# A change to a kernel

A Trainium2 kernel in raw Bass. Each change is traced through the code before it is run; then its result is given, and at the end why.

## The inputs

From the reference program:

~~~python
D_MODEL = 1024
BATCH = 1
SEQ = 512
DEPTH = 1
CHUNK = 64
D_MIX = D_MODEL
HEAD_DIM = 64
D_RWKV = D_MIX // 2
D_SB = D_MIX - D_RWKV
H_RWKV = D_RWKV // HEAD_DIM
H_SB = D_SB // HEAD_DIM
DECAY_LORA = 64
ICLR_LORA = 64
GATE_LORA = 128
VRES_LORA = 32
C_RWKV = 3 * D_RWKV + DECAY_LORA + ICLR_LORA + GATE_LORA
C_IN = C_RWKV + 3 * D_SB
SB_BLOCK = 128
N_EXPERTS = 32
TOP_K = 4
D_FF_EXPERT = D_MODEL
SWIGLU_ALPHA = 1.702
SWIGLU_LIMIT = 7.0
MOE_BLOCK = 128
NORM_EPS = 1e-6
GN_EPS = 1e-5 * HEAD_DIM
L2_EPS = 1e-12
CONV_WIDTH_A = D_MODEL // 2
CONV_K = 3
N_HEADS = 8
N_KV_GROUPS = 2
HEADS_PER_GROUP = N_HEADS // N_KV_GROUPS
ATTN_WIDTH = N_HEADS * HEAD_DIM
KV_WIDTH = N_KV_GROUPS * HEAD_DIM
CMP_BLOCK = 32
CMP_STRIDE = 16
SEL_BLOCK = 64
N_SEL = 16
WINDOW = 512
Q_BLOCK = 128
N_NSA_BRANCH = 3
ROPE_THETA = 10000.0
D_FF = 2816
N_MERGE = 2
EPS = 1e-6
NEG = -1e30
FORCE = 1e9
IN_COLS = sum(SPLIT_SIZES)
_drawn_inputs = setup_inputs
def setup_inputs(seed=0):
    out = dict(first_inputs(seed))
    for name, value in second_inputs(seed + 1).items():
        if name != "x":
            out[name + "_2"] = value
    return out
def setup_inputs(seed=0):
    import zlib
    import numpy as np
    out = dict(_drawn_inputs(seed))
    spreads = {}
    factors = {'norm1_g': 4.444,
     'decay_up': 2.854,
     'iclr_a0': 3.349,
     'k_k': 15.176,
     'lnx_w': 29.619,
     'lnx_b': 28.436,
     'q_norm_g': 6.024,
     'k_norm_g': 8.0,
     'sb_out_g': 18.217,
     'router_b': 15.018,
     'exp_b1': 8.0,
     'exp_b2': 25.41,
     'norm1_g_2': 3.165,
     'q_norm_g_2': 34.812,
     'k_norm_g_2': 34.208,
     'cmp_k_pe_2': 23.743,
     'cmp_v_pe_2': 33.072,
     'norm2_g_2': 15.36,
     'ffn_conv_b_2': 22.551,
     'norm2_g': 4.672}
    for name, (base, spread) in spreads.items():
        noise = np.random.default_rng([zlib.crc32(name.encode()), seed]).standard_normal(out[name].shape)
        drawn = base * np.exp(spread * noise) if base else spread * noise
        out[name] = jnp.asarray(drawn.astype(out[name].dtype))
    for name, factor in factors.items():
        out[name] = (out[name] * factor).astype(out[name].dtype)
    return out
~~~

## The kernel

This version passes the check below. Parts that the changes do not touch are left out, as marked.

~~~python
from contextlib import ExitStack
import numpy as np
import concourse.bass as bass
from concourse import mybir
ALU = mybir.AluOpType
ACT = mybir.ActivationFunctionType
AX = mybir.AxisListType
F32 = mybir.dt.float32
I32 = mybir.dt.int32
U32 = mybir.dt.uint32
BF16 = mybir.dt.bfloat16
P = 128
T = 512
D = 1024
KD = D // P
NT = T // P
HD = 64
NH = 8
EXPERTS = 32
TOP_K = 4
# ... lines 21 to 27 left out
TURN = float(2 * np.pi)
TURN_PARTS = (6.28125, float(np.float32(0.0019350051879882812)), float(np.float32(2 * np.pi - 6.28125 - 0.0019350051879882812)))
ROUNDER = 1.5 * 2.0 ** 23
PI_LOW = 3.1415925
DECAY_K = float(np.exp(-0.5))
# ... lines 33 to 36 left out
MAX_CHUNK = 4096
SLOTS = 6
QT4 = 4
SG = 32
GROUPS = 3
CAP = GROUPS * SG
MAX_PASS = -(-T // CAP)
# ... lines 44 to 59 left out
def constants():
# ... lines 61 to 64 left out
    row, col = i[:, None], i[None, :]
    put("ident", row == col)
    put("head_ones", row // HD == col // HD)
    put("ones", 1.0)
    put("neg_tri", -1.0 * (row >= col))
    put("neg_ones", -1.0)
    put("strict", row < col)
    put("incl", row <= col)
    put("incl_too", row <= col)
    put("sb_mask", np.where(row < col, 0.0, NEG))
    r64, c64 = row % HD, i[None, :HD]
# ... lines 76 to 80 left out
    put("hsel", np.concatenate([2 * n + row // HD == i[None, :16] for n in range(HEAD_TILES)], 1))
    put("iota", col)
    put("causal", np.where(col <= row, 0.0, NEG))
    end = np.arange(32) * CMP_STRIDE + CMP_BLOCK - 1
    ok = np.stack([end[None, :] <= (row + P * q) for q in range(4)], 1)
# ... lines 86 to 89 left out
    put("token", QT4 * np.concatenate([np.concatenate([i[:, None], np.full((P, 1), t * P)], 1) for t in range(NT)], 1))
    put("quarter", row // SG)
# ... lines 92 to 149 left out
    before = [[("gu", KF - 5, 3)] * 2, [("gu", KF - 3, 3)] * 2, [("fd", 0, 7), ("fd", 0, 3)], [("fd", 1, 7), ("fd", 1, 3)]]
# ... lines 151 to 156 left out
def loop_fills():
    ends, total = [], 0
    for key in LOOP_FILLS:
        total += 4 if key[0] == "mg" else KD
        ends.append(total)
    out, done = [], 0
    for p in range(PAIRS):
        done += loop_steps(p)
        out.append([k for k, e in zip(LOOP_FILLS, ends) if done - loop_steps(p) < e <= done])
    assert done == total
    return out
def program(nc, a, out):
# ... lines 169 to 205 left out
    with ExitStack() as ctx:
        def sb(name, shape, dt=F32):
            return ctx.enter_context(nc.sbuf_tensor(name, shape, dt))
        def sem(name):
            return ctx.enter_context(nc.semaphore(name))
        ring = sb("ring", [P, SLOTS * MAX_CHUNK])
# ... lines 212 to 215 left out
        arena = sb("arena", [P, 32 * T])
# ... lines 217 to 220 left out
        small = sb("small", [P, 132])
# ... lines 222 to 228 left out
        def A(i, n=1):
            return arena[:, i * T:(i + n) * T]
        def R(i, n=1):
# ... lines 232 to 236 left out
        tables_in, x_in, up_in = (sem(n) for n in ("tables_in", "x_in", "up_in"))
        slot_in = [sem(f"slot_in{s}") for s in range(SLOTS)]
        wo_in, moe_in = sem("wo_in"), sem("moe_in")
        ada_used = sem("ada_used")
        evac = [sem(f"evac{i}") for i in range(8)]
        filled = sem("filled")
        sq_ready, ss_done, rs_ready, h_ready = (sem(n) for n in ("sq_ready", "ss_done", "rs_ready", "h_ready"))
        tables_act, tables_dve, mod_mm, z_scaled = (sem(n) for n in ("tables_act", "tables_dve", "mod_mm", "z_scaled"))
        gates_lo, kk0_ready, kk2_ready, rk_ready, mid_ready, exp_ready = (sem(n) for n in (
            "gates_lo", "kk0_ready", "kk2_ready", "rk_ready", "mid_ready", "exp_ready"))
        prep_done = sem("prep_done")
        t1_mm, t1_sb, xn_mm, x_sb, xt_mm, xt_sb = (sem(n) for n in ("t1_mm", "t1_sb", "xn_mm", "x_sb", "xt_mm", "xt_sb"))
        inv_mm, inv_sb, am_mm, am_sb, y_sb, inverse_ready = (sem(n) for n in (
            "inv_mm", "inv_sb", "am_mm", "am_sb", "y_sb", "inverse_ready"))
        w_mm, w_sb, u_mm, u_sb, y_mm, s_mm, s_sb = (sem(n) for n in (
            "w_mm", "w_sb", "u_mm", "u_sb", "y_mm", "s_mm", "s_sb"))
        var_ready, std_ready, yn_ready = sem("var_ready"), sem("std_ready"), sem("yn_ready")
        mix_ready = sem("mix_ready")
        qk2_ready, qkn_ready = sem("qk2_ready"), sem("qkn_ready")
        l_mm, ln_ready, sp_ready, r_mm, r_masked, wt_ready, o_mm, o_sb = (sem(n) for n in (
            "l_mm", "ln_ready", "sp_ready", "r_mm", "r_masked", "wt_ready", "o_mm", "o_sb"))
        on_ready = sem("on_ready")
        dve_chain, act_chain = sem("dve_chain"), sem("act_chain")
        top_ready, eg_ready, route_ready, npass_ready = (sem(n) for n in (
            "top_ready", "eg_ready", "route_ready", "npass_ready"))
        w1_in = [sem(f"w1_in{k}") for k in range(KD)]
        w2_in = [sem(f"w2_in{q}") for q in range(QT4)]
        h2_out, rows_in, y_out, idx_used, y_free = (sem(n) for n in ("h2_out", "rows_in", "y_out", "idx_used", "y_free"))
        b1_in, w1_free, w2_free = (sem(n) for n in ("b1_in", "w1_free", "w2_free"))
        oh_ready, idx_mm, idx_f, idx_sb, gx_sb, glu_ready, lin_ready, sig_ready, act_ready = (sem(n) for n in (
            "oh_ready", "idx_mm", "idx_f", "idx_sb", "gx_sb", "glu_ready", "lin_ready", "sig_ready", "act_ready"))
# ... lines 268 to 275 stand in the diff
        cw_in = sem("cw_in")
        x2_ready, sums_ready = sem("x2_ready"), sem("sums_ready")
        scaled_ready = sem("scaled_ready")
        x2_tile, sq2_ready = sem("x2_tile"), sem("sq2_ready")
        qn_sq, qn_rt, q_ready, k_ready, kc_sq, kc_rt, kc_ready = (sem(n) for n in (
            "qn_sq", "qn_rt", "q_ready", "k_ready", "kc_sq", "kc_rt", "kc_ready"))
        cs_ready, cp_exp, cp_ready, co_mm, co_sb = (sem(n) for n in ("cs_ready", "cp_exp", "cp_ready", "co_mm", "co_sb"))
        s2_mm, mx_ready, p_ready, pt_mm, pt_sb, o2_mm, yb_ready = (sem(n) for n in (
            "s2_mm", "mx_ready", "p_ready", "pt_mm", "pt_sb", "o2_mm", "yb_ready"))
        hid_mm, hid_sb, kvc_mm = (sem(n) for n in ("hid_mm", "hid_sb", "kvc_mm"))
        mg_ready, conv_ready, silu_ready, out_sent = (sem(n) for n in ("mg_ready", "conv_ready", "silu_ready", "out_sent"))
# ... lines 287 to 304 left out
        hflat = hT[:, :, :].rearrange("p k t -> p (k t)")
# ... lines 306 to 312 left out
        LOW = [packed(hflat[:, g * T:(g + 1) * T]) for g in range(NT)]
        L21 = [packed(hflat[:, (4 + g) * T:(5 + g) * T]) for g in range(NT)]
# ... lines 315 to 318 left out
        am_first = hflat[:, 0:6 * T].rearrange("p (h n) -> p h n", h=NH)
        am_second = [x.rearrange("p (h n) -> p h n", h=4) for x in (A(28, 3), A(0, 3))]
        AM = lambda k, h: am_first[:, h, :] if k % 2 == 0 else am_second[h // 4][:, h % 4, :]
        W_sb = hflat[:, 6 * T:7 * T]
        U_sb = hflat[:, 7 * T:8 * T]
# ... lines 324 to 329 left out
        mids = small[:, 0:16].rearrange("p (c k) -> p c k", c=4)
        nmids = small[:, 16:32].rearrange("p (c k) -> p c k", c=4)
        emid = small[:, 32:48].rearrange("p (c k) -> p c k", c=4)
        dec = small[:, 48:64].rearrange("p (c k) -> p c k", c=4)
        omka = small[:, 64:68]
        omu = small[:, 68:68 + NZ]
        cond = small[:, 84:92]
        sigc = small[:, 92:100]
# ... lines 338 to 344 stand in the diff
        XG = A(2, 2)[:, 0:KD * CAP].rearrange("p (k s) -> p k s", k=KD)
        wide = lambda i: A(i, 2)[:, 0:GROUPS * 256].rearrange("p (s n) -> p s n", s=GROUPS)
        G = wide(4)
        SGM = wide(6)
        LIN = wide(8)
        aT2 = A(10, 2)[:, 0:GROUPS * 256]
        aT2k = aT2.rearrange("p (s t c i) -> p s t c i", s=GROUPS, t=QT4, c=2)
        GT = G.rearrange("p s (t r c) -> p (s t) c r", t=QT4, c=2)
        Y = wide(12)
        OH = A(22)[:, 0:256].bitcast(BF16)[:, 0:NT * P].rearrange("p (t s) -> p t s", t=NT)
        OH_ID = A(22)[:, 256:320].bitcast(BF16)[:, 0:NT * 2 * GROUPS].rearrange("p (t g i) -> p t g i", t=NT, g=GROUPS)
        SLOT_GROUP = A(23)[:, 0:136].rearrange("p (t e) -> p t e", t=NT)
        SLOT_IN = A(23)[:, 136:272].rearrange("p (t e) -> p t e", t=NT)
        hid_psum = psum[:, 0:GROUPS * T].rearrange("p (s i n) -> p s i n", s=GROUPS, i=2)
        token = small[:, 4:4 + NT].bitcast(BF16).rearrange("p (t i) -> p t i", t=NT)
        picks = A(27).rearrange("p (i e) -> p i e", e=EXPERTS)
        GATE_T = A(26)[0:EXPERTS, :]
        B1_ROWS = hflat[:, 0:T]
# ... lines 363 to 369 stand in the diff
        SEL = route[:, 128:256].rearrange("p (t e) -> p t e", t=NT)
        GATE = route[:, 256:384].rearrange("p (t e) -> p t e", t=NT)
        GTMP = route[:, 384:416]
        POS = route[:, 416:416 + 4 * 34].rearrange("p (t e) -> p t e", t=NT)
        TOPV = route[:, 552:584].rearrange("p (t e) -> p t e", t=NT)
        TOPF = route[:, 584:616].rearrange("p (t e) -> p t e", t=NT)
        TOPG = route[:, 616:632].rearrange("p (t e) -> p t e", t=NT)
# ... lines 377 to 383 stand in the diff
        slot_token = small[:, 8:8 + GROUPS].bitcast(U32)
        slot_f = small[:, 0:GROUPS]
        choice_at = small[:, 48:64]
# ... lines 387 to 392 stand in the diff
        q_tok = A(0, 4).rearrange("p (t n) -> p t n", t=NT)
        kv_tok = A(4, 4).rearrange("p (t n) -> p t n", t=NT)
        kv_pe = [[A(8), A(30)], [A(9), A(31)]]
        QT = A(10, 4).rearrange("p (c t) -> p c t", c=4)
        KselT, KwinT = A(14), A(15)
        yaT = A(16, 4).rearrange("p (c t) -> p c t", c=4)
# ... lines 399 to 440 left out
        place2, total = {}, [16 * sum(v == s for v in slot_of.values()) for s in range(SLOTS)]
        last_in = {}
        before = {}
        for n, (name, reader) in enumerate(chunks2):
# ... lines 445 to 449 left out
            total[s] += 16 * (2 if name == "kc" or name[0] == "fi" else 1)
            place2[name] = (s, total[s])
        for name, reader in down_loads():
            s = (4, 1)[name[1] % 2] + name[2]
            before[name] = reader
            total[s] += 16
            place2[name] = (s, total[s])
# ... lines 457 to 459 left out
        room = [hflat.rearrange("p (k t) -> p k t", t=HALF), A(KF, 10).rearrange("p (k t) -> p k t", t=HALF)]
# ... lines 461 to 521 left out
        def _(sp):
# ... lines 523 to 531 left out
            for (kind, i), s, after in loads:
                if after is not None and kind == "ada" and s == 2 or kind == "win" and type(after) is int:
                    sp.wait_ge(ada_used, after + 1)
                elif after is not None:
# ... lines 536 to 539 left out
                dst = ring[:, s * MAX_CHUNK:s * MAX_CHUNK + KD * width].rearrange("p (k n) -> p k n", k=KD)
                sp.dma_start(dst, src).then_inc(slot_in[s], 16)
# ... lines 542 to 559 left out
            sp.sem_inc(w1_free, QT4 * KD)
            sp.sem_inc(w2_free, QT4 * KD)
            def load_w1(it, e):
                for k in range(KD):
                    sp.wait_ge(w1_free, it * (QT4 * KD) + QT4 * (k + 1))
                    sp.dma_start(w1_slot(k), w1_d[bass.ds(e, 1), k].rearrange("o p n -> p (o n)")).then_inc(w1_in[k], 16)
            def load_w2(it, e):
                for q in range(QT4):
                    sp.wait_ge(w2_free, it * (QT4 * KD) + QT4 * (2 * q + 2))
                    sp.dma_start(w2_pair(q), w2_d[bass.ds(e, 1), q].rearrange("o p n -> p (o n)")).then_inc(w2_in[q], 16)
# ... lines 570 to 574 left out
            passes = sp.value_load(n_pass[0:1, 0:1], min_val=1, max_val=MAX_PASS)
            last = sp.value_load(n_pass[0:1, 1:2], min_val=EXPERTS - 1, max_val=MAX_PASS * EXPERTS - 1)
            load_w1(1, 1)
            with sp.Fori(0, last - 1) as i:
                load_w1(i + 2, (i + 2) % EXPERTS)
                load_w2(i + 1, (i + 1) % EXPERTS)
            load_w2(last, EXPERTS - 1)
            w_in2 = a["w_in_2"][0].rearrange("(k p) n -> p k n", p=P)
            w_fi = a["w_ffn_in_2"][0].rearrange("(k p) n -> p k n", p=P)
            w_fo = a["w_ffn_out_2"][0].rearrange("(k p) n -> p k n", p=P)
# ... lines 585 to 592 stand in the diff
                got = slot_in[place2[name][0]]
                if name == "q2":
                    sp.dma_start(slot2(name, KD, 512), w_in2[:, :, Q2:Q2 + 512]).then_inc(got, 16)
                elif name == "kv2":
                    sp.dma_start(slot2(name, KD, 512), w_in2[:, :, KV2:KV2 + 512]).then_inc(got, 16)
                elif name == "kc":
                    sp.dma_start(slot2(name, KD, 280)[:, :, 0:256], w_in2[:, :, KC:KC + 256]).then_inc(got, 16)
# ... lines 600 to 603 left out
                elif name in ("wa", "wb"):
                    sp.dma_start(slot2(name, 4, D), w_a if name == "wa" else w_b).then_inc(got, 16)
# ... lines 606 to 608 left out
                elif name[0] == "w_o":
                    sp.dma_start(slot2(name, 4, D), w_o[:, 4 * name[1]:4 * name[1] + 4, :]).then_inc(got, 16)
# ... lines 611 to 626 left out
                tile_evacuated(sp, ("fd", q, 2))
                sp.dma_start(o[:, 2 * q, :], xT[:, 2 * q, :]).then_inc(out_sent, 16)
            sp.wait_ge(out_sent, 16 * KD)
        @block.gpsimd
        def _(pool):
            pool.sem_inc(idx_used, 1)
            pool.sem_inc(y_free, 1)
# ... lines 634 to 639 stand in the diff
                pool.sem_inc(pool_turn, 1)
                for g in range(GROUPS):
                    pool.indirect_dma_start(XR[:, g, :], None, h2_quarters, bass.IndirectOffsetOnAxis(ap=slot_token[:, g:g + 1], axis=0))\
# ... lines 643 to 653 stand in the diff
            y_rows = y_d.rearrange("(e s i) n -> e s i n", s=GROUPS, i=SG)
# ... lines 655 to 674 stand in the diff
                src = a[name][0].rearrange("(i d) n -> d i n", d=HD)
                for g in range(2):
                    pool.dma_start(cmp_w1[j][g * HD:(g + 1) * HD, :, :], src).then_inc(cw_in, 16)
            for j, name in enumerate(("cmp_k_w2_2", "cmp_v_w2_2")):
                pool.dma_start(cmp_w2[j * HD:(j + 1) * HD, :], a[name][0]).then_inc(cw_in, 16)
        @block.scalar
        def _(act):
# ... lines 682 to 692 left out
            def root(stage):
                if stage != 2:
                    act.wait_ge(ss_done, (1, 2, None, 3)[stage])
                act.activation(rstd, bank[SS_BANK[stage]][:, :], ACT.Sqrt, scale=1.0 / D, bias=eps(0)).then_inc(rs_ready, 1)
# ... lines 697 to 752 left out
            act.activation(small[:, 32:48], small[:, 0:16], ACT.Exp, scale=-1.0).then_inc(exp_ready, 1)
# ... lines 754 to 846 left out
            for t in range(NT):
                for i in range(2):
                    take(("ht", t, i), h2_split[:, t, 4 * i:4 * i + 4], ACT.Copy,
                         bank[plan.bank(("ht", t, i))][:, :].rearrange("p (k q r) -> p k q r", k=4, q=QT4))
# ... lines 851 to 860 left out
            passes = act.value_load(n_pass[0:1, 0:1], min_val=1, max_val=MAX_PASS)
            def load_b1(e):
                rows = a["exp_b1"][0][bass.ds(e, 1), :].rearrange("o (m q x) -> o q m x", q=QT4, x=64)
                for q in range(QT4):
                    act.dma_start(B1_ROWS[q * SG:q * SG + 1].rearrange("p (m x) -> p m x", x=64), rows[:, q]).then_inc(b1_in, 16)
# ... lines 866 to 869 left out
            with act.Fori(0, passes) as j:
                load_b1(0)
                with act.Fori(0, EXPERTS - 1) as e:
# ... lines 873 to 879 left out
                act.wait_ge(mix_mm, j * (NT + KD) + (NT + KD))
# ... lines 881 to 981 left out
            def keep(m, n, dst, reader):
# ... lines 983 to 985 left out
                take(key, dst, ACT.Copy, bank[plan.bank(key)][:, 0:HALF])
# ... lines 987 to 1009 left out
        def _(dve):
# ... lines 1011 to 1023 left out
            def row(name):
# ... lines 1025 to 1029 left out
            def conv(dst, src, w, bias, signal=None):
                if bias is None:
                    link(dve.tensor_scalar(dst, src, w[2], None, ALU.mult))
                else:
                    link(dve.tensor_scalar(dst, src, w[2], bias, ALU.mult, ALU.add))
                link(dve.scalar_tensor_tensor(out=dst[:, 1:T], in0=src[:, 0:T - 1], scalar=w[1], in1=dst[:, 1:T], op0=ALU.mult, op1=ALU.add))
                ins = dve.scalar_tensor_tensor(out=dst[:, 2:T], in0=src[:, 0:T - 2], scalar=w[0], in1=dst[:, 2:T], op0=ALU.mult, op1=ALU.add)
                if signal is None:
# ... lines 1038 to 1040 left out
            def add_product(m, n, dst, kept):
# ... lines 1042 to 1045 left out
                dve.tensor_tensor(dst, kept[0], bank[b][:, 0:HALF], ALU.add).then_inc(evac[b], 1)
# ... lines 1047 to 1093 left out
            link(dve.tensor_copy(small[:, 120:124], u_pos[:, :]))
            ang, turns = trig[:, 128:256], trig[:, 256:384]
            for t in range(NT):
                ins = dve.tensor_scalar(ang[:, t * 32:(t + 1) * 32], const("inv_freq"), small[:, 120 + t:121 + t], None, ALU.mult)
# ... lines 1098 to 1221 left out
            dve.sem_inc(qkn_ready, HEAD_TILES)
# ... lines 1223 to 1284 left out
            def take_step(step):
                if step is None:
# ... lines 1287 to 1383 left out
            for t in range(NT):
                b = plan.bank(("lg", t))
                dve.wait_ge(filled, plan.at["lg", t] + 1)
                link_evac(dve.tensor_tensor(LG[:, t, :], bank[b][:, 0:EXPERTS], row("router_b"), ALU.add), ("lg", t))
# ... lines 1388 to 1390 left out
            dve.tensor_tensor(TOPG, TOPV[:, :, 0:TOP_K], TOPV[:, :, 0:1].to_broadcast([P, NT, TOP_K]), ALU.subtract).then_inc(top_ready, 1)
# ... lines 1392 to 1394 left out
            link(dve.tensor_copy(TOPF, top_idx[:, :, :]))
            every = const("expert")[:, None, :].to_broadcast([P, NT, EXPERTS])
            for r in range(TOP_K):
                ins = dve.tensor_tensor(PICK[r], every, TOPF[:, :, r:r + 1].to_broadcast([P, NT, EXPERTS]), ALU.is_equal)
            link(ins)
            dve.tensor_tensor(SEL, PICK[0], PICK[1], ALU.add)
            link(dve.tensor_tensor(GATE, PICK[2], PICK[3], ALU.add))
            link(dve.tensor_tensor(SEL, SEL, GATE, ALU.add))
# ... lines 1403 to 1406 left out
            link(dve.tensor_tensor(TOPG, TOPG, GSUM[:, :, None].to_broadcast([P, NT, TOP_K]), ALU.mult))
            for r in range(TOP_K):
                ins = dve.tensor_tensor(PICK[r], PICK[r], TOPG[:, :, r:r + 1].to_broadcast([P, NT, EXPERTS]), ALU.mult)
            link(ins)
            dve.tensor_tensor(GATE, PICK[0], PICK[1], ALU.add)
            link(dve.tensor_tensor(PICK[2], PICK[2], PICK[3], ALU.add))
            link_to(dve.tensor_tensor(GATE, GATE, PICK[2], ALU.add), route_ready)
            for t in range(NT):
                b = plan.bank(("pos", t))
                dve.wait_ge(filled, plan.at["pos", t] + 1)
                link_evac(dve.scalar_tensor_tensor(out=POS[:, t, 0:EXPERTS], in0=bank[b][:, 0:EXPERTS], scalar=1.0, in1=SEL[:, t, :],
                                                   op0=ALU.add, op1=ALU.mult), ("pos", t))
            link(dve.tensor_scalar(POS[:, :, 0:EXPERTS], POS[:, :, 0:EXPERTS], -1.0, None, ALU.add))
            link(dve.memset(POS[:, :, EXPERTS:EXPERTS + 2], -1.0))
# ... lines 1421 to 1423 left out
            link(dve.tensor_scalar(NPF[:, 1:2], NPF[:, 0:1], CAP + 0.5, 1.0, ALU.is_gt, ALU.add))
            for n in range(2, MAX_PASS):
                link(dve.scalar_tensor_tensor(out=NPF[:, 1:2], in0=NPF[:, 0:1], scalar=n * CAP + 0.5, in1=NPF[:, 1:2],
                                              op0=ALU.is_gt, op1=ALU.add))
            link(dve.tensor_scalar(NPF[:, 2:3], NPF[:, 1:2], float(EXPERTS), -1.0, ALU.mult, ALU.add))
            dve.tensor_copy(n_pass[:, :], NPF[:, 1:3]).then_inc(npass_ready, 1)
            dve.sem_inc(lin_ready, 1)
            dve.sem_inc(ye_sb, 1)
            dve.sem_inc(aT_sb, 1)
            dve.sem_inc(gx_sb, 1)
# ... lines 1434 to 1440 stand in the diff
                dve.stream_shuffle(B1_ALL, B1_ROWS, [0] * SG).then_inc(moe_chain, 1)
            def mark_slots(j, n):
                dve.wait_ge(idx_mm, j * LOOKS + n + 1)
                for t in range(NT):
                    dve.tensor_scalar(OH[:, t, :].rearrange("p (q s) -> p q s", q=QT4), const("iota", SG)[:, None, :].to_broadcast([P, QT4, SG]), SLOT_IN[:, t, bass.ds(n, 1)], None, ALU.is_equal)
                    ins = dve.scalar_tensor_tensor(out=OH_ID[:, t, :, :], in0=const("iota", GROUPS)[:, :, None].to_broadcast([P, GROUPS, 2]),
                                                   scalar=SLOT_GROUP[:, t, bass.ds(n, 1)], op0=ALU.is_equal, op1=ALU.mult,
                                                   in1=token[:, t, None, :].to_broadcast([P, GROUPS, 2]))
                ins.then_inc(oh_ready, 1)
            def split_slots(j):
                dve.tensor_scalar(SLOT_GROUP, POS, float(SG), None, ALU.is_ge).then_inc(choice_chain, 1)
                dve.wait_ge(choice_chain, j * CHOICE_LINKS + 1)
                dve.scalar_tensor_tensor(out=SLOT_GROUP, in0=POS, scalar=2.0 * SG, in1=SLOT_GROUP, op0=ALU.is_ge, op1=ALU.add).then_inc(choice_chain, 1)
                dve.wait_ge(choice_chain, j * CHOICE_LINKS + 2)
                dve.scalar_tensor_tensor(out=SLOT_IN, in0=SLOT_GROUP, scalar=-float(SG), in1=POS, op0=ALU.mult, op1=ALU.add).then_inc(choice_chain, 1)
                dve.wait_ge(choice_chain, j * CHOICE_LINKS + 3)
            def turn_rows(j, n):
                dve.wait_ge(rows_in, (j * LOOKS + n) * (16 * GROUPS) + 16 * GROUPS)
                dve.wait_ge(w1_free, (j * EXPERTS + n) * (QT4 * KD) + QT4 * KD)
                dve.transpose(XG.rearrange("p k (g s) -> p g k s", g=GROUPS), XR.rearrange("p g (k r) -> p g k r", k=KD)).then_inc(gx_sb, 1)
            def look_up(j, n):
                i = j * LOOKS + n
                dve.wait_ge(idx_mm, i + 2)
                dve.tensor_reduce(slot_f, bank[7][:, 0:2 * GROUPS].rearrange("p (g i) -> p g i", g=GROUPS), AX.X, ALU.add).then_inc(idx_f, 1)
# ... lines 1465 to 1467 left out
            def activations(j, e):
                it = j * EXPERTS + e
                dve.wait_ge(moe_chain, it * LINKS + 1)
                dve.wait_ge(aT_sb, it + 1)
                dve.wait_ge(w1_free, it * (QT4 * KD) + 2 * QT4 * KD)
                half = lambda i: (hid_psum[:, :, i, :], B1[:, None, i, :].to_broadcast([P, GROUPS, 256]))
                dve.tensor_tensor(G, *half(0), ALU.add).then_inc(moe_chain, 1)
                dve.wait_ge(moe_chain, it * LINKS + 2)
                dve.tensor_scalar(G, G, 7.0, None, ALU.min).then_inc(glu_ready, 1)
                dve.tensor_tensor(LIN, *half(1), ALU.add).then_inc(lin_ready, 1)
                dve.wait_ge(lin_ready, it + 2)
                dve.tensor_scalar(LIN, LIN, 7.0, -7.0, ALU.min, ALU.max).then_inc(moe_chain, 1)
                dve.wait_ge(moe_chain, it * LINKS + 3)
                dve.scalar_tensor_tensor(out=LIN, in0=LIN, scalar=1.0, in1=G, op0=ALU.add, op1=ALU.mult).then_inc(moe_chain, 1)
                dve.wait_ge(moe_chain, it * LINKS + 4)
                dve.wait_ge(sig_ready, it + 1)
                dve.tensor_tensor(G, LIN, SGM, ALU.mult).then_inc(act_ready, 1)
            def turn_activations(j, e):
                it = j * EXPERTS + e
                dve.wait_ge(act_ready, it + 1)
                dve.wait_ge(w2_free, it * (QT4 * KD) + QT4 * KD)
                dve.transpose(aT2.rearrange("p (m c i) -> p m c i", c=2, i=SG), GT).then_inc(aT_sb, 1)
            def take_rows(j, e):
                it = j * EXPERTS + e
                dve.wait_ge(w2_free, it * (QT4 * KD) + 2 * QT4 * KD)
                dve.wait_ge(y_free, it + 1)
                dve.tensor_copy(Y, psum[:, 3 * T:3 * T + GROUPS * 256].rearrange("p (s n) -> p s n", s=GROUPS)).then_inc(ye_sb, 1)
            by_tile = lambda x: x.rearrange("p (t r) -> p t r", t=NT)
            with dve.Fori(0, passes) as j:
# ... lines 1497 to 1500 left out
                turn_rows(j, 0)
                bias_arrived(j, 0)
                mark_slots(j, 2)
                spread_bias()
                turn_rows(j, 1)
                activations(j, 0)
                turn_activations(j, 0)
                look_up(j, 2)
                for t in range(NT):
                    for r in range(TOP_K):
                        ins = dve.scalar_tensor_tensor(out=picks[:, t * TOP_K + r, :], in0=const("expert"), scalar=TOPF[:, t, r:r + 1],
                                                       in1=POS[:, t, 0:EXPERTS], op0=ALU.is_equal, op1=ALU.mult)
                ins.then_inc(choice_chain, 1)
# ... lines 1514 to 1530 stand in the diff
                    turn_rows(j, e + 2)
                    activations(j, e + 1)
# ... lines 1533 to 1554 stand in the diff
                                             op0=ALU.mult, op1=ALU.add).then_inc(x2_tile, 1)
                dve.memset(GATE_T, 0.0)
                dve.tensor_scalar(POS, POS, -float(CAP), None, ALU.add).then_inc(passed, 1)
                dve.wait_ge(passed, j + 1)
            dve.sem_inc(x2_ready, 1)
            norm_plain(2, "norm1_g_2")
            for t in range(NT):
# ... lines 1562 to 1600 left out
            for t in range(NT):
# ... lines 1602 to 1606 left out
                link(dve.tensor_tensor(q, q, row("q_norm_g_2")[:, None, :].to_broadcast([P, 8, HD]), ALU.mult))
                src = q_tok[:, t, :].rearrange("p (j c d) -> p j c d", j=2, c=4)
                dst = q_tok[:, t, :].rearrange("p (c j d) -> p j c d", j=2, c=4)
                link_to(rotate(8, src[:, :, :, 0:32], src[:, :, :, 32:64], dst[:, :, :, 0:32], dst[:, :, :, 32:64], t), q_ready)
                k = kk_tok(t)
                link(dve.tensor_tensor(k, k, stats[:, t, 8:12].rearrange("p (b g) -> p b g", b=2)[:, :, :, None].to_broadcast([P, 2, 2, HD]), ALU.mult))
                g = row("k_norm_g_2")[:, HD:3 * HD].rearrange("p (b d) -> p b d", b=2)[:, :, None, :].to_broadcast([P, 2, 2, HD])
# ... lines 1614 to 1624 left out
            dve.tensor_tensor(halves(kcn), halves(kcn), row("k_norm_g_2")[0:N_CMP, None, 0:HD].to_broadcast([N_CMP, 2, HD]), ALU.mult)\
# ... lines 1626 to 1745 left out
            def sum_act(i):
# ... lines 1747 to 1756 left out
                for dst, x, y in ops:
                    dve.tensor_tensor(dst, x, y, ALU.subtract).then_inc(h_ready, 1)
# ... lines 1759 to 1810 left out
        def _(pe):
            mm = pe.matmul
            def turn(key, parts, rows=P):
                b = plan.bank(key)
                pe.wait_ge(evac[b], plan.turn(key))
                for c, x in enumerate(parts):
                    ins = pe.transpose(bank[b][0:rows, c * P:(c + 1) * P], x, ident)
                ins.then_inc(filled, 1)
            def fill(key, parts, cols=T, tiles_from=None):
# ... lines 1820 to 1822 left out
                dst = bank[b][:, 0:cols]
                for i, (l, r) in enumerate(parts):
                    if tiles_from is not None:
                        pe.wait_ge(h_ready, tiles_from + i + 1)
                    ins = mm(dst, l, r, start=(i == 0), stop=(i == len(parts) - 1))
# ... lines 1828 to 1962 left out
            def small_products(dst, left, right, signal):
                for h in range(NH):
                    for half in range(2):
                        ps = slice(HD * half, HD * half + HD)
                        ins = mm(dst[ps, h * HD:(h + 1) * HD], left[ps, h, :], right[ps, h, :], start=True, stop=True)
# ... lines 1968 to 2049 left out
            def do_step(step):
                if step is None:
# ... lines 2052 to 2079 left out
            def sums(h, kts):
                pe.wait_ge(sp_ready, h * NT + NT)
                for kt in kts:
                    dst = sb_sums(kt)
                    ins = mm(dst, const("neg_tri"), sb_e(h, kt), start=False, stop=True, skip_group_check=True)
                    for k2 in range(kt + 1, NT):
                        ins = mm(dst[:, (k2 - kt) * P:], const("neg_ones"), sb_e(h, k2), start=False, stop=True, skip_group_check=True)
# ... lines 2087 to 2173 left out
            for t in range(NT):
                ins = pe.transpose(bank[b][0:EXPERTS, t * P:(t + 1) * P], GATE[:, t, :], ident)
# ... lines 2176 to 2180 left out
            pe.sem_inc(idx_mm, 1)
            pe.wait_ge(npass_ready, 1)
            passes = pe.value_load(n_pass[0:1, 0:1], min_val=1, max_val=MAX_PASS)
            def number_slots(j, n):
                pe.wait_ge(oh_ready, j * LOOKS + (n + 1))
                for t in range(NT):
                    ins = mm(bank[7][:, 0:2 * GROUPS], OH[:, t, :], OH_ID[:, t, :, :],
                             start=(t == 0), stop=(t == NT - 1))
                ins.then_inc(idx_mm, 1)
            def hidden(j, e):
                it = j * EXPERTS + e
                pe.wait_ge(gx_sb, j * TURNS + (e + 2))
                pe.wait_ge(lin_ready, it + 1)
                for k in range(KD):
                    pe.wait_ge(w1_in[k], it * 16 + 16)
                    w = w1_slot(k).rearrange("p (m q x) -> p q m x", q=QT4, x=64)
                    for s in range(GROUPS):
                        for q in range(QT4):
                            ins = mm(bank[s][q * SG:(q + 1) * SG, :], XG[:, k, s * SG:(s + 1) * SG], w[:, q],
                                     start=(k == 0), stop=(k == KD - 1))
                            if s == GROUPS - 1:
                                ins.then_inc(w1_free, 1)
            def rows(j, e):
                it = j * EXPERTS + e
                pe.wait_ge(aT_sb, it + 2)
                pe.wait_ge(ye_sb, it + 1)
                for k in range(KD):
                    if k % 2 == 0:
                        pe.wait_ge(w2_in[k // 2], it * 16 + 16)
                    for s in range(GROUPS):
                        for q in range(QT4):
                            ins = mm(bank[3 + s // 2][q * SG:(q + 1) * SG, (s % 2) * 256:(s % 2 + 1) * 256], aT2k[:, s, k // 2, k % 2, :],
                                     w2_slot(k)[:, q * 256:(q + 1) * 256], start=(k == 0 and s != 1), stop=(k == KD - 1),
                                     skip_group_check=True)
                            if s == GROUPS - 1:
                                ins.then_inc(w2_free, 1)
            with pe.Fori(0, passes) as j:
                number_slots(j, 0)
                number_slots(j, 1)
# ... lines 2220 to 2230 stand in the diff
                for m in range(KD):
# ... lines 2232 to 2238 stand in the diff
                        if m == KD - 1 or t == NT - 1:
                            ins.then_inc(mix_mm, 1)
                for k in range(KD):
                    pe.wait_ge(sq2_ready, j * KD + (k + 1))
                    ins = mm(bank[SS_BANK[2]][:, :], ones, square2[:, k, :], start=(k == 0), stop=(k == KD - 1))
                ins.then_inc(mix_mm, 1)
# ... lines 2245 to 2325 left out
            def turn_compressed(t):
                pe.wait_ge(cp_ready, t + 1)
                for i in range(2):
                    turn(("cT", t, i), [crow[t % 2][:, (4 * i + c) * N_CMP:(4 * i + c + 1) * N_CMP] for c in range(4)], rows=N_CMP)
# ... lines 2330 to 2367 left out
            def loop_products():
                for key in LOOP_FILLS:
                    b = plan.bank(key)
                    if key[0] == "mg":
# ... lines 2372 to 2375 left out
                        w = slot2("wa", 4, D)
# ... lines 2377 to 2432 left out
            wb = slot2("wb", 4, D)
# ... lines 2434 to 2440 left out
            for m in range(KD):
                fill(("w_o", m), [(slot2(("w_o", k // 4), 4, D)[:, k % 4, m * P:(m + 1) * P], mix2(k)) for k in range(KD)])
# ... lines 2443 to 2496 left out
def kernel(**inputs):
# ... lines 2498 to 2523 left out
    a = {n: nc.dram_tensor(f"in_{n}", x.shape, mybir.dt.from_np(x.dtype), kind="ExternalInput").ap() for n, x in arrays.items()}
    out = nc.dram_tensor("out_0_dram", (D, T), F32, kind="ExternalOutput").ap()
# ... lines 2526 to 2528 left out
~~~

## The check

Each version is built for the chip and then run in the instruction-level simulator with its race detector on. The run must end, and the outputs must be finite and agree with the reference within bounds. A version can fail by a data race, a semaphore race, a deadlock, NaN or inf, wrong values, a read of memory that it has not written, or a refusal by the build. The simulator fills memory that was never written with NaN and refuses most reads of bytes that still belong to an earlier tile.

## Change 1, to the kernel above

~~~diff
--- before.py
+++ after.py
@@ -268,8 +268,9 @@
         aT_sb, ye_sb = (sem(n) for n in ("aT_sb", "ye_sb"))
         rows_ready, mix_mm, sum_ready, choice_chain, passed = (sem(n) for n in (
             "rows_ready", "mix_mm", "sum_ready", "choice_chain", "passed"))
-        yr_in = [sem(f"yr_in{t}") for t in range(NT - 1)]
-        yr_last = [sem(f"yr_last{r}") for r in range(TOP_K)]
+        yr_in = [sem(f"yr_in{t}") for t in range(NT)]
+        late_in = sem("late_in")
+        yr_last = [sem(f"yr_last{t}") for t in range(NT)]
         square2 = A(0, KD).rearrange("p (k t) -> p k t", k=KD)
         SS_BANK = (4, 0, 0, 4)
         moe_chain, pool_turn = sem("moe_chain"), sem("pool_turn")
@@ -338,7 +339,8 @@
         hsum = small[:, 100:108]
         h2_tok = A(0, 8).rearrange("p (t n) -> p t n", t=NT)
         h2_d = nc.dram_tensor("h2_rows", (T, D), F32).ap()
-        y_d = nc.dram_tensor("expert_rows", (EXPERTS * CAP, D), F32).ap()
+        y_d = nc.dram_tensor("expert_rows", ((EXPERTS - 2) * CAP, D), F32).ap()
+        y_late = [nc.dram_tensor(f"late_rows{i}", (CAP, D), F32).ap() for i in range(2)]
         XR = A(0, 2)[:, 0:GROUPS * 256].rearrange("p (g n) -> p g n", g=GROUPS)
         h2_quarters = h2_d.rearrange("t (q n) -> (t q) n", q=QT4)
         h2_split = h2_tok.rearrange("p t (q k r) -> p t k q r", q=QT4, k=KD)
@@ -363,7 +365,11 @@
         B1_ALL = hflat[:, T:2 * T]
         B1 = B1_ALL.rearrange("p (i n) -> p i n", i=2)
         B2 = hflat[0:EXPERTS, 4 * T:6 * T]
-        YR = [A(i, 2) for i in (14, 16, 18, 20, 0, 2, 4, 6, 8, 10, 12, 22, 24, 30, 14, 16)]
+        yr_room = [A(14, 2), A(16, 2), A(18, 2), A(20, 2), A(24, 2), A(30, 2), hflat[:, 2 * T:4 * T], hflat[:, 6 * T:8 * T]]
+        YR = yr_room + [yr_room[i] for i in (1, 2, 3, 5)] + [yr_room[6], yr_room[7], A(0, 2), A(2, 2)]
+        TOTAL = YR[::TOP_K]
+        YR_LATE = [[A(4, 2), A(6, 2), A(8, 2), yr_room[2]], [yr_room[3], yr_room[5], yr_room[7], A(0, 2)]]
+        LATE = (EXPERTS - 2, EXPERTS - 1)
         router_w = A(31)[:, 0:KD * EXPERTS].rearrange("p (k n) -> p k n", k=KD)
         route = A(28, 2)
         LG = route[:, 0:128].rearrange("p (t e) -> p t e", t=NT)
@@ -377,7 +383,7 @@
         GSUM = route[:, 632:636]
         PICK = [route[:, 640 + 128 * r:768 + 128 * r].rearrange("p (t e) -> p t e", t=NT) for r in range(3)] + [LG]
         NPF = route[:, 636:640]
-        LOOKS = EXPERTS + 2
+        LOOKS = EXPERTS + 1
         TURNS = EXPERTS + 1
         top_idx = sb("top_idx", [P, NT, 8], U32)
         n_pass = sb("n_pass", [P, 2], I32)
@@ -387,6 +393,9 @@
         choice_in = small[:, 64:80]
         choice_gate = small[:, 80:96]
         choice_row = small[:, 16:32].bitcast(U32)
+        late_at = small[:, 96:104].rearrange("p (t i) -> p t i", t=NT)
+        late_gate = small[:, 104:112].rearrange("p (t i) -> p t i", t=NT)
+        late_row = small[:, 112:120].bitcast(U32).rearrange("p (t i) -> p t i", t=NT)
         w1_slot = lambda k: ring[:, k * 2 * FF:(k + 1) * 2 * FF]
         w2_pair = lambda q: ring[:, KD * 2 * FF + q * 2 * D:KD * 2 * FF + (q + 1) * 2 * D]
         w2_slot = lambda k: w2_pair(k // 2)[:, (k % 2) * D:(k % 2 + 1) * D]
@@ -585,8 +594,8 @@
             w_a = a["w_a_out_2"][0].rearrange("(k p) n -> p k n", p=P)
             w_b = a["w_b_out_2"][0].rearrange("(k p) n -> p k n", p=P)
             w_o = a["w_o_2"][0].rearrange("(k p) n -> p k n", p=P)
-            for r in range(TOP_K):
-                sp.wait_ge(yr_last[r], passes * 16)
+            for t in range(NT):
+                sp.wait_ge(yr_last[t], passes * 16)
             for name, _ in chunks2:
                 if before[name]:
                     sp.wait_ge(filled, plan.at[before[name]] + 1)
@@ -634,6 +643,8 @@
             pool.wait_ge(h2_out, 16)
             pool.wait_ge(npass_ready, 1)
             passes = pool.value_load(n_pass[0:1, 0:1], min_val=1, max_val=MAX_PASS)
+            CHOICE_STEPS = 11
+            CHOICE_LINKS = CHOICE_STEPS + NT * (TOP_K + 1)
             def gather(j, n):
                 pool.wait_ge(idx_sb, j * LOOKS + (n + 1))
                 pool.wait_ge(gx_sb, j * TURNS + (n + 1))
@@ -643,11 +654,14 @@
                         .then_inc(rows_in, 16)
                 pool.wait_ge(rows_in, (j * LOOKS + n) * (16 * GROUPS) + 16 * GROUPS)
                 pool.sem_inc(idx_used, 1)
-            def store(j, e):
+            def store(j, e, rows=None):
                 pool.wait_ge(ye_sb, j * EXPERTS + (e + 2))
                 pool.sem_inc(pool_turn, 1)
                 for q in range(QT4):
-                    dst = y_rows[bass.ds(e, 1)][:, :, :, q * 256:(q + 1) * 256].rearrange("a s i n -> i (a s) n")
+                    if rows is None:
+                        dst = y_rows[bass.ds(e, 1)][:, :, :, q * 256:(q + 1) * 256].rearrange("a s i n -> i (a s) n")
+                    else:
+                        dst = rows.rearrange("(s i) n -> s i n", s=GROUPS)[:, :, q * 256:(q + 1) * 256].rearrange("s i n -> i s n")
                     pool.dma_start(dst, Y[q * SG:(q + 1) * SG]).then_inc(y_out, 16)
                 pool.wait_ge(y_out, j * (16 * QT4 * EXPERTS) + e * (16 * QT4) + 16 * QT4)
                 pool.sem_inc(y_free, 1)
@@ -655,20 +669,36 @@
             with pool.Fori(0, passes) as j:
                 for n in range(3):
                     gather(j, n)
-                with pool.Fori(0, EXPERTS - 1) as e:
+                with pool.Fori(0, EXPERTS - 2) as e:
                     gather(j, e + 3)
                     store(j, e)
-                store(j, EXPERTS - 1)
                 pool.wait_ge(rows_ready, j + 1)
                 pool.sem_inc(pool_turn, 1)
-                for i in range(NT * TOP_K):
-                    if i == 14:
-                        pool.wait_ge(sum_ready, j * NT + 1)
-                        pool.wait_ge(mix_mm, j * (NT + KD) + 1)
+                for t in range(NT):
+                    if t >= 2:
+                        if t == 2:
+                            pool.wait_ge(choice_chain, j * CHOICE_LINKS + CHOICE_STEPS + TOP_K * 2)
+                        else:
+                            pool.wait_ge(gx_sb, j * TURNS + (EXPERTS + 2))
+                            pool.wait_ge(w1_free, (j * EXPERTS + EXPERTS) * (QT4 * KD) + QT4 * KD)
                         pool.sem_inc(pool_turn, 1)
-                    landed = yr_last[i % TOP_K] if i // TOP_K == NT - 1 else yr_in[i // TOP_K]
-                    pool.indirect_dma_start(YR[i], None, y_d, bass.IndirectOffsetOnAxis(ap=choice_row[:, i:i + 1], axis=0))\
-                        .then_inc(landed, 16)
+                    for r in range(TOP_K):
+                        i = t * TOP_K + r
+                        pool.indirect_dma_start(YR[i], None, y_d, bass.IndirectOffsetOnAxis(ap=choice_row[:, i:i + 1], axis=0))\
+                            .then_inc(yr_in[t], 16)
+                store(j, LATE[0], y_late[0])
+                pool.wait_ge(aT_sb, j * EXPERTS + (EXPERTS + 1))
+                pool.wait_ge(choice_chain, j * CHOICE_LINKS + CHOICE_STEPS + TOP_K * 3)
+                pool.sem_inc(pool_turn, 1)
+                for t in range(NT):
+                    pool.indirect_dma_start(YR_LATE[0][t], None, y_late[0], bass.IndirectOffsetOnAxis(ap=late_row[:, t, 0:1], axis=0))\
+                        .then_inc(late_in, 16)
+                store(j, LATE[1], y_late[1])
+                pool.wait_ge(choice_chain, j * CHOICE_LINKS + CHOICE_STEPS + TOP_K * NT)
+                pool.sem_inc(pool_turn, 1)
+                for t in range(NT):
+                    pool.indirect_dma_start(YR_LATE[1][t], None, y_late[1], bass.IndirectOffsetOnAxis(ap=late_row[:, t, 1:2], axis=0))\
+                        .then_inc(yr_last[t], 16)
                 pool.wait_ge(passed, j + 1)
             pool.wait_ge(x2_ready, 1)
             for j, name in enumerate(("cmp_k_w1_2", "cmp_v_w1_2")):
@@ -1434,7 +1464,8 @@
             dve.wait_ge(npass_ready, 1)
             passes = dve.value_load(n_pass[0:1, 0:1], min_val=1, max_val=MAX_PASS)
             LINKS = 4
-            CHOICE_LINKS = 8 + NT * (TOP_K - 1)
+            CHOICE_STEPS = 11
+            CHOICE_LINKS = CHOICE_STEPS + NT * (TOP_K + 1)
             def bias_arrived(j, e):
                 dve.wait_ge(b1_in, (j * EXPERTS + e) * (16 * QT4) + 16 * QT4)
             def spread_bias():
@@ -1514,17 +1545,26 @@
                 dve.wait_ge(choice_chain, j * CHOICE_LINKS + 4)
                 dve.tensor_reduce(choice_at, picks, AX.X, ALU.add).then_inc(choice_chain, 1)
                 dve.wait_ge(choice_chain, j * CHOICE_LINKS + 5)
-                dve.tensor_scalar(choice_in, choice_at, 0.0, float(CAP - 1), ALU.max, ALU.min).then_inc(choice_chain, 1)
+                dve.tensor_scalar(choice_in, choice_at, 0.0, float(CAP - 1), ALU.max, ALU.min)
+                dve.tensor_scalar(late_at, POS[:, :, LATE[0]:LATE[1] + 1], 0.0, float(CAP - 1), ALU.max, ALU.min).then_inc(choice_chain, 1)
                 dve.wait_ge(choice_chain, j * CHOICE_LINKS + 6)
                 dve.scalar_tensor_tensor(out=by_tile(GTMP[:, 0:NT * TOP_K]), in0=TOPF[:, :, 0:TOP_K], scalar=float(CAP),
                                          in1=by_tile(choice_in), op0=ALU.mult, op1=ALU.add)
+                dve.tensor_copy(late_row, late_at)
+                dve.tensor_tensor(late_gate, late_at, POS[:, :, LATE[0]:LATE[1] + 1], ALU.is_equal)
                 dve.tensor_tensor(choice_gate, choice_in, choice_at, ALU.is_equal).then_inc(choice_chain, 1)
                 dve.wait_ge(choice_chain, j * CHOICE_LINKS + 7)
-                dve.tensor_copy(choice_row, GTMP[:, 0:NT * TOP_K])
+                dve.tensor_scalar(choice_row, GTMP[:, 0:NT * TOP_K], float(LATE[0] * CAP - 1), None, ALU.min)
+                dve.tensor_tensor(late_gate, late_gate, GATE[:, :, LATE[0]:LATE[1] + 1], ALU.mult)
                 dve.tensor_tensor(by_tile(choice_gate), by_tile(choice_gate), TOPG, ALU.mult).then_inc(choice_chain, 1)
                 dve.wait_ge(choice_chain, j * CHOICE_LINKS + 8)
+                dve.tensor_scalar(by_tile(choice_in), TOPF[:, :, 0:TOP_K], LATE[0] - 0.5, None, ALU.is_lt).then_inc(choice_chain, 1)
+                dve.wait_ge(choice_chain, j * CHOICE_LINKS + 9)
+                dve.tensor_tensor(choice_gate, choice_gate, choice_in, ALU.mult).then_inc(choice_chain, 1)
+                dve.wait_ge(choice_chain, j * CHOICE_LINKS + 10)
                 dve.sem_inc(rows_ready, 1)
-                with dve.Fori(0, EXPERTS - 1) as e:
+                dve.sem_inc(choice_chain, 1)
+                with dve.Fori(0, EXPERTS - 2) as e:
                     bias_arrived(j, e + 1)
                     mark_slots(j, e + 3)
                     spread_bias()
@@ -1533,22 +1573,37 @@
                     take_rows(j, e)
                     turn_activations(j, e + 1)
                     look_up(j, e + 3)
-                take_rows(j, EXPERTS - 1)
+                def add_row(t, n, row, gate, done):
+                    if n == 0:
+                        ins = dve.tensor_scalar(TOTAL[t], row, gate, None, ALU.mult)
+                    else:
+                        ins = dve.scalar_tensor_tensor(out=TOTAL[t], in0=row, scalar=gate, in1=TOTAL[t], op0=ALU.mult, op1=ALU.add)
+                    ins.then_inc(done, 1)
+                def sum_rows(t):
+                    dve.wait_ge(yr_in[t], j * (16 * TOP_K) + 16 * TOP_K)
+                    for r in range(TOP_K):
+                        if r:
+                            dve.wait_ge(choice_chain, j * CHOICE_LINKS + CHOICE_STEPS + t * TOP_K + r)
+                        add_row(t, r, YR[t * TOP_K + r], choice_gate[:, t * TOP_K + r:t * TOP_K + r + 1], choice_chain)
+                bias_arrived(j, LATE[1])
+                sum_rows(0)
+                spread_bias()
+                sum_rows(1)
+                turn_rows(j, EXPERTS)
+                activations(j, LATE[1])
+                take_rows(j, LATE[0])
+                turn_activations(j, LATE[1])
+                sum_rows(2)
+                sum_rows(3)
+                take_rows(j, LATE[1])
+                dve.wait_ge(late_in, j * (16 * NT) + 16 * NT)
+                dve.wait_ge(choice_chain, j * CHOICE_LINKS + CHOICE_STEPS + NT * TOP_K)
                 for t in range(NT):
-                    if t < NT - 1:
-                        dve.wait_ge(yr_in[t], j * (16 * TOP_K) + 16 * TOP_K)
-                    total = YR[t * TOP_K]
-                    for r in range(TOP_K):
-                        if t == NT - 1:
-                            dve.wait_ge(yr_last[r], j * 16 + 16)
-                        gate = choice_gate[:, t * TOP_K + r:t * TOP_K + r + 1]
-                        if r == 0:
-                            ins = dve.tensor_scalar(total, total, gate, None, ALU.mult)
-                        else:
-                            dve.wait_ge(choice_chain, j * CHOICE_LINKS + (8 + t * (TOP_K - 1) + r))
-                            ins = dve.scalar_tensor_tensor(out=total, in0=YR[t * TOP_K + r], scalar=gate, in1=total,
-                                                           op0=ALU.mult, op1=ALU.add)
-                        ins.then_inc(choice_chain if r < TOP_K - 1 else sum_ready, 1)
+                    add_row(t, TOP_K, YR_LATE[0][t], late_gate[:, t, 0:1], choice_chain)
+                for t in range(NT):
+                    dve.wait_ge(yr_last[t], j * 16 + 16)
+                    dve.wait_ge(choice_chain, j * CHOICE_LINKS + CHOICE_STEPS + NT * TOP_K + t + 1)
+                    add_row(t, TOP_K + 1, YR_LATE[1][t], late_gate[:, t, 1:2], sum_ready)
                 for m in range(KD):
                     dve.wait_ge(mix_mm, j * (NT + KD) + (NT + m))
                     dve.scalar_tensor_tensor(out=xT[:, m, :], in0=bank[m][:, :], scalar=mod[:, 40 + m:41 + m], in1=xT[:, m, :],
@@ -2220,11 +2275,13 @@
                 pe.wait_ge(idx_sb, j * LOOKS + 2)
                 hidden(j, 0)
                 number_slots(j, 2)
-                with pe.Fori(0, EXPERTS - 1) as e:
+                with pe.Fori(0, EXPERTS - 2) as e:
                     hidden(j, e + 1)
                     rows(j, e)
                     pe.wait_ge(idx_sb, j * LOOKS + e + 3)
                     number_slots(j, e + 3)
+                hidden(j, EXPERTS - 1)
+                rows(j, EXPERTS - 2)
                 rows(j, EXPERTS - 1)
                 pe.wait_ge(moe_in, 32)
                 pe.wait_ge(ye_sb, j * EXPERTS + (EXPERTS + 1))
@@ -2232,7 +2289,7 @@
                     mm(bank[m][:, :], B2[:, m * P:(m + 1) * P], GATE_T, start=True, stop=True)
                 for t in range(NT):
                     pe.wait_ge(sum_ready, j * NT + (t + 1))
-                    total = YR[t * TOP_K]
+                    total = TOTAL[t]
                     for m in range(KD):
                         ins = mm(bank[m][:, t * P:(t + 1) * P], total[:, m * P:(m + 1) * P], ident, start=False, stop=True,
                                  skip_group_check=True)
~~~

### Trace

1. Hunks in order.
   - Semaphores: `yr_in` goes from 3 to 4, `late_in` is new, `yr_last` is per tile.
   - DRAM: `y_d` shrinks to 30*96 = 2880 rows, and two `y_late` tensors of 96 rows appear.
   - Row buffers: `YR` is rebuilt from eight rooms (A14, A16, A18, A20, A24, A30, hflat 2T:4T, hflat 6T:8T) plus A0 and A2. `TOTAL`, `YR_LATE` and `LATE` = (30, 31) are added.
   - `LOOKS` goes from 34 to 33. `late_at`, `late_gate`, `late_row` take small[96:120].
   - SP: final waits are per tile. Pool: loop of 30, row gathers moved ahead of the last two stores, two late gathers.
   - DVE: `CHOICE_STEPS` = 11, three more choice steps, loop of 30, tail unrolled with sums interleaved. PE: loop of 30, tail unrolled, `TOTAL[t]` read.

2. Look-up counts with LOOKS 33. PE `number_slots` runs n = 0, 1, 2, then e+3 = 3..32, which is 33. DVE `mark_slots` and the visible `look_up(j, e + 3)` end at 32. Pool gathers 0, 1, 2, then 3..32, so `rows_in` gains 33*48 per pass. `turn_rows` runs 0, 1, then 2..31 in the loop, then `turn_rows(j, EXPERTS)`, n = 32: 33 = TURNS, and it waits for exactly (32)*48+48. The initial calls in lines 1497 to 1500 are left out, but the loop shift is one on every engine, so 33 agrees.

3. Expert counts at the tail, pass 0.
   - PE `hidden(31)` waits gx_sb >= 33. The initial 1 plus turns 0..31 gives 33. It waits lin_ready >= 32, and 1 plus activations 0..30 gives 32.
   - `rows(30)` waits aT_sb >= 32, from `turn_activations(30)` at e = 29, and ye_sb >= 31, from `take_rows(29)`.
   - `rows(31)` waits aT_sb >= 33 and ye_sb >= 32, from the tail's `turn_activations` and `take_rows(j, LATE[0])`.
   - DVE `activations(31)` waits w1_free >= 31*32+64 = 1056 = 32+32*32, that is, hidden(31) finished. Bias 31 and one `spread_bias` give moe_chain 31*4+1. The tail repeats what the old trip e = 30 did, less one look-up.

4. Can the new interleaving lock? Pool at t = 2 waits choice_chain 11+8 = 19. `sum_rows(0)` and `sum_rows(1)` need only `yr_in[0]` and `yr_in[1]`, which are issued before. At t = 3 it waits gx_sb >= 34, from `turn_rows(32)`; that needs gather 32, issued in trip 29, and hidden(31), which needs none of pool's later work.
   Then `store(30)` needs ye_sb >= 32. DVE reaches `take_rows(30)` before `sum_rows(2)`, with y_free at 1+30 = 31 as required.
   Late gather 0 waits aT_sb >= 33 and chain 23, met by `sum_rows(2)`. `sum_rows(3)` needs `yr_in[3]`, already issued. `store(31)` needs `take_rows(31)`, whose y_free 32 comes from `store(30)`. Late gather 1 waits 27, reached by `sum_rows(3)`. SP's load_w2(31) depends on rows(30) only. The order is acyclic.

5. choice_chain by hand: split 1..3, picks 4, reduce 5, clamp 6, gate equality 7, row and gate products 8, `is_lt` 9, mask product 10, then `dve.sem_inc(choice_chain, 1)` makes 11, behind a wait for 10. Sums bring 16 (27) and late 0 brings four (31). CHOICE_LINKS = 11+4*5 = 31. `add_row(t, r)` waits 11+4t+r, exactly the preceding addition. Late 1 waits 27+t+1, which is late 0 of tile t. Only DVE increments this semaphore, and in order, so no wait can be met by a different mix.

6. Unsignalled instructions before a signalled one: late_row and late_gate in step 7 precede `choice_gate`, which signals. Does that signal cover them? The Trainium skill's PSUM page states that VectorE's queue is strict FIFO, and the signalled instruction is last. `rows_ready` stands behind a wait for 10, and the next reader of each value waits 6, 7, 8 or 9. choice_in is overwritten in step 9 after its readers signalled 7. This closes.

7. Buffer reuse. YR[0..7] are the eight rooms, YR[8..11] = A16, A18, A20, A30, YR[12..15] = hflat 2T, hflat 6T, A0, A2. TOTAL = A14, A24, A16, hflat 2T.
   - t = 2 overwrites YR1, YR2, YR3, YR5; all are read by chain 19.
   - t = 3 overwrites YR6 and YR7 (read by 19), A0 = XR (last read by `turn_rows(32)`, gx_sb 34), and A2 = XG (last read by hidden(31), awaited through w1_free; last written by that turn).
   - Late 0: A4, A6, A8 are G, SGM, LIN. The transposed read of G for 31 is behind aT_sb 33, itself after act_ready 32, after SGM and LIN were read and sig_ready awaited. A18 was YR[9], read by chain 23.
   - Late 1: A20, A30, hflat 6T and A0 were YR10, YR11, YR13, YR14, read by 27.
   No late room equals a TOTAL, so dropping pool's wait on sum_ready and mix_mm removes a guard whose overwrite is gone.

8. Rooms used earlier than before, while experts 30 and 31 run: do they meet live data? A22, A23 (slots), A26 (GATE_T), A27, A28-29 (route, holding GATE and TOPF), A10 and A12 are avoided. In hflat, B1 takes 0:2T and B2 4T:6T, and the rooms take the rest. The transposes of hT precede h2_out, which pool awaited, and the logits precede npass_ready. Left-out lines might name other users; none printed does.

9. DRAM rows. y_d is gathered only after `store(29)` awaited y_out, and all 96 slots of each expert are stored. A late choice is clamped to 30*96-1 = 2879, a row that has been written, and its gate is multiplied by `TOPF < 29.5` = 0. late_row lies in 0..95 and the gather follows the matching y_out wait. The store shape [32, 3, 256] equals Y's quarter. No unwritten row is read.

10. Values. late_gate is 1 only where clamping leaves POS unchanged, so unselected (-1) and other-pass slots vanish, and it is multiplied by GATE, built from the same TOPG products. GATE is not rewritten in the printed loop. Sixteen masked rows plus two late rows count each choice once.

11. The position of eps is left out.

12. Next pass: pool waits `passed`, which DVE raises after every mix_mm wait, so PE has read all TOTALs and DVE all late rows before any gather or store returns. square2 (A0..7) is produced after x2_tile, which follows the last A0 and A4 reads on DVE. SP's ring loads wait yr_last, now issued after store(31), so rows(31) has left the ring.

13. Weighing: every count and reuse that is printed agrees. The riskiest new access is late gather 0 landing on G, SGM and LIN, closed by `pool.wait_ge(aT_sb, j * EXPERTS + (EXPERTS + 1))`. What remains is unseen owners of small[108:120] or of the hflat rooms. The forecast is that the version passes.

Verdict before the run: it passes the check (chance of passing: 84 in 100).

### Result

The version passed the check.

## Why change 1 passed

A near version failed with a data race:

~~~text
RaceCondition: Single-core race (core 0)
WRITE(arena) without proper synchronization with prior op WRITE(arena) that updates yr_in1 to 32, but this WRITE only waited on yr_in1 >= 0. Both are SDMA packets (numbered per (queue, engine) ring, over the whole run, in the order their producers registered them): prior is packets on SWDGE queue 0 (qPoolDynamic) engines 0,1,2,3,4,5,6,7,8,9,10,11,12,13,14,15 (#224 on engine 0); current is packets on SWDGE queue 0 (qPoolDynamic) engines 0,1,2,3,4,5,6,7,8,9,10,11,12,13,14,15 (#230 on engine 0): same ring (engine 0), but no packet from #224 up to (not including) #230 carries DMB or WB, and a bit  [cut]
[cut]
~~~

From that version to this one:

~~~diff
--- before.py
+++ after.py
@@ -677,6 +677,7 @@
                 for t in range(NT):
                     if t >= 2:
-                        pool.wait_ge(choice_chain, j * CHOICE_LINKS + CHOICE_STEPS + TOP_K * (t - 1))
-                        if t == 3:
+                        if t == 2:
+                            pool.wait_ge(choice_chain, j * CHOICE_LINKS + CHOICE_STEPS + TOP_K * 2)
+                        else:
                             pool.wait_ge(gx_sb, j * TURNS + (EXPERTS + 2))
                             pool.wait_ge(w1_free, (j * EXPERTS + EXPERTS) * (QT4 * KD) + QT4 * KD)
~~~

The easiest place to break was the tile 2 gathers. `YR[8..11]` reuse `yr_room[i] for i in (1, 2, 3, 5)`. Rooms 1, 2 and 3 held tile 0's rows, but room 5, `A(30, 2)`, is `YR[5]`, a row of tile 1.

With `CHOICE_STEPS = 11`, `sum_rows(0)` brings `choice_chain` to 15 and `sum_rows(1)` brings it to 19. `sum_rows(1)` begins by waiting for all 64 on `yr_in[1]`. The printed `t == 2` branch waits for `CHOICE_STEPS + TOP_K * 2` = 19, so `YR[5]` has landed and been read before `YR[11]` is written.

The near version waited for `TOP_K * (t - 1)`, which is 15 at t = 2. That covers tile 0 only. Its message names a prior write that "updates yr_in1 to 32", the second tile 1 gather, i = 5, and a later write that waited on "yr_in1 >= 0". The later write is likely i = 11: #224 to #230 is six apart, as 5 to 11 is, if each gather takes one number.

The same ring gave no protection: the message says no packet between carries a barrier, and the Trainium skill's DMA page says that two DMAs through one engine are unordered without a completion wait. At t = 3 both versions have passed 19, which covers `YR[6]` and `YR[7]`.

The trace in hindsight. The forecast was right. Step 7 decided it: "t = 2 overwrites YR1, YR2, YR3, YR5; all are read by chain 19". `YR[5]` is read by the addition that brings the count to 17, so a wait for 15 is too early, as the near version's failure confirms, and the wait for 19 covers it.

Step 10 is false in "Sixteen masked rows plus two late rows": a token has `TOP_K` = 4 masked rows plus two late ones; over four tiles that is 16 plus 8.

Steps 2, 8 and 11 rested on left-out lines (the initial calls, and possible owners of the rooms and of `small[:, 108:120]`), and step 12 assumed where `square2` is produced. The simulator pass shows no conflict there in this run; the chip was not run.

To carry over. When gathered rows are put into reused rooms, list for each new row which tile last held its room, and check that the wait before the gather covers the latest of those tiles, since the DMA ring itself gives no order between two gathers' writes to one room.
